# A change to a kernel

A Trainium2 kernel in raw Bass. Each change is traced through the code before it is run; then its result is given, and at the end why.

## The inputs

From the reference program:

~~~python
D_MODEL = 1024
BATCH = 1
SEQ = 256
DEPTH = 1
DEC_BATCH = 8
DEC_SEQ = 1
PAST_LEN = 2048
PAGE_SIZE = 128
D_RNN = D_MODEL
RNN_HEADS = 16
RNN_BLOCK = D_RNN // RNN_HEADS
CONV_W = 4
RG_C = 8.0
SSD_EXPAND = 2
D_INNER = SSD_EXPAND * D_MODEL
SSD_HEAD_DIM = 64
SSD_HEADS = D_INNER // SSD_HEAD_DIM
SSD_GROUPS = 4
HEADS_PER_GROUP = SSD_HEADS // SSD_GROUPS
D_STATE = 128
SSD_CONV_DIM = D_INNER + 2 * SSD_GROUPS * D_STATE
CHUNK = 128
N_EXPERTS = 32
TOP_K = 4
D_EXPERT = D_MODEL
SWIGLU_LIMIT = 7.0
SWIGLU_ALPHA = 1.702
EXPERT_BLOCK = 128
EPS = 1e-6
IN_SPLITS = (D_RNN,
             2 * D_RNN,
             2 * D_RNN + D_INNER,
             2 * D_RNN + D_INNER + SSD_CONV_DIM,
             2 * D_RNN + D_INNER + SSD_CONV_DIM + SSD_HEADS,
             2 * D_RNN + D_INNER + SSD_CONV_DIM + SSD_HEADS + D_MODEL)
N_IN = IN_SPLITS[-1] + D_MODEL
kernel_name = 'hybrid_rglru_ssd_moe_step'
~~~

The reference program's inputs, by name, type and shape:

~~~text
x_prompt: float32 [1, 256, 1024]
x_sample: float32 [8, 1, 1024]
state_lru_conv: float32 [1, 8, 3, 1024]
state_lru_h: float32 [1, 8, 1024]
state_ssd_conv: float32 [1, 8, 3, 3072]
state_ssd: float32 [1, 8, 32, 64, 128]
norm_mix: float32 [1, 1024]
w_in: float32 [1, 1024, 9248]
conv_lru_w: float32 [1, 4, 1024]
conv_lru_b: float32 [1, 1024]
w_rg: float32 [1, 16, 64, 64]
b_rg: float32 [1, 16, 64]
w_ig: float32 [1, 16, 64, 64]
b_ig: float32 [1, 16, 64]
lam: float32 [1, 1024]
w_proj_a: float32 [1, 1024, 1024]
conv_ssd_w: float32 [1, 4, 3072]
conv_ssd_b: float32 [1, 3072]
dt_bias: float32 [1, 32]
a_log: float32 [1, 32]
d_skip: float32 [1, 32]
ssd_norm: float32 [1, 2048]
w_proj_b: float32 [1, 2048, 1024]
w_out: float32 [1, 1024, 1024]
norm_ffn: float32 [1, 1024]
w_router: float32 [1, 1024, 32]
b_router: float32 [1, 32]
w_gate_up: float32 [1, 32, 1024, 2048]
b_gate_up: float32 [1, 32, 2048]
w_down: float32 [1, 32, 1024, 1024]
b_down: float32 [1, 32, 1024]
norm_final: float32 [1024]
~~~

## The kernel

This version passes the check below. Parts that the changes do not touch are left out, as marked.

~~~python
from contextlib import ExitStack
import concourse.bass as bass
from concourse import mybir
from concourse.alu_op_type import AluOpType as ALU
ACT = mybir.ActivationFunctionType
F32 = mybir.dt.float32
U32 = mybir.dt.uint32
I32 = mybir.dt.int32
AXX = mybir.AxisListType.X
P = 128
D = 1024
KT = D // P
# ... lines 13 to 20 left out
HEADS, HD, GROUPS, NS = 32, 64, 4, 128
HPG = HEADS // GROUPS
E, TOPK, SLOTS = 32, 4, 64
# ... lines 24 to 27 left out
NCONV = 32
GATE, Z, GA, GB, NPLAIN = 0, 8, 24, 32, 40
# ... lines 30 to 32 left out
FILLED = sum(map(len, FILL))
SLOT = 2048
NSLOT = 12
WIDE = 2 * SLOT
MSLOT = 8
ROUND = 2
QUADS = E // 4
QUAD = 4 * SLOTS
PAIR = 2 * SLOTS
PAIRS = E // 2
CHUNKS = 12
WARM = 14
def build(nc, a):
    with ExitStack() as ctx:
# ... lines 47 to 50 left out
        ring = sb("ring", [P, NSLOT * SLOT])
        pc_t = sb("plain_conv", [P, (NPLAIN + NCONV) * NT])
        plain_t, conv_t = pc_t[:, 0:NPLAIN * NT], pc_t[:, NPLAIN * NT:(NPLAIN + NCONV) * NT]
        xT_t = sb("xT", [P, KT * NT])
        exn_t = sb("exn", [P, SLOT + KT * NT])
        ex_t, xnT_t = exn_t[:, 0:SLOT], exn_t[:, SLOT:SLOT + KT * NT]
        ident = sb("ident", [P, P])
        ones = sb("ones", [P, P])
        before = sb("before", [P, P])
# ... lines 60 to 67 left out
        plain = plain_t[:, :].rearrange("p (t n) -> p t n", n=NT)
# ... lines 69 to 71 left out
        stream = [ring[:, s * SLOT:(s + 1) * SLOT] for s in range(NSLOT)]
        wide = [ring[:, s * WIDE:(s + 1) * WIDE] for s in range(6)]
        wide += [exn_t[:, 0:WIDE], pc_t[:, NPLAIN * NT - SLOT:NPLAIN * NT + SLOT]]
        A0 = 4 * SLOT
# ... lines 76 to 79 left out
        x_sq = [arena(T0, D), arena(T0 + D, D), arena(T0 + 2 * D, D)]
        x_diag = arena(T0 + 3 * D, 3 * P).rearrange("p (t n) -> p t n", n=P)
        rows_c = arena(T0 + 3 * D + 3 * P, P)
        ssq0, rms0 = small[:, 136:139], small[:, 140:143]
        lru = [arena(T0 + i * KT * NT, KT * NT).rearrange("p (t n) -> p t n", n=NT) for i in range(3)]
        x_rows = plain_t[:, 0:3 * D].rearrange("p (t d) -> p t d", d=D)
        hist_rows = plain_t[:, 3 * D:7 * D]
        rows_a = plain_t[:, 7 * D:7 * D + P]
        rows_b = plain_t[:, 7 * D + P:7 * D + 2 * P]
        h0_rows = plain_t[:, 7 * D + 2 * P:8 * D + 2 * P]
        gw = plain_t[:, GB * NT:GB * NT + 16 * P].rearrange("p (g t c) -> p g t c", g=2, t=KT)
        b_rg, b_ig, lam = vec[:, 0:8], vec[:, 8:16], vec[:, 16:24]
        ssd_norm, n_ffn, n_mix, dskip = vec[:, 24:40], vec[:, 40:48], vec[:, 48:56], vec[:, 56:72]
        sp4, sp8n = vec[:, 72:80], vec[:, 80:88]
        lt = [small[:, 8 * i:8 * i + 8] for i in range(5)]
        h0T = small[:, 64:128].rearrange("p (t b) -> p t b", b=TS)
        dsk = small[:, 128:130]
        dt_b, a_log, a_neg = hv[:, 0:1], hv[:, 1:2], hv[:, 2:3]
        xd = arena(0, 2 * 2048).rearrange("p (c h q) -> p c h q", c=2, h=HEADS)
        b_tok = arena(4096, 1024).rearrange("p (c g n) -> p c g n", c=2, g=GROUPS)
        s0T = arena(5120, 2048)
        fin_st = arena(7168, 1024).rearrange("p (r t n) -> p r t n", r=2, t=4)
        m_dec = [arena(o, 1024).rearrange("p (h q) -> p h q", h=HPG) for o in (8192, T0 + 5248)]
        yT = arena(T0, 16 * NT).rearrange("p (t n) -> p t n", n=NT)
        c_dec = [arena(o, 1024).rearrange("p (h q) -> p h q", h=HPG) for o in (T0 + 4224, 4096)]
        xw = [arena(o, 1536).rearrange("p (w h q) -> p w h q", w=3, h=HPG) for o in (T0 + 5248, T0)]
        cb = plain_t[:, GA * NT:GA * NT + 1024].rearrange("p (c g q) -> p c g q", c=2, g=GROUPS)
        hist_out = plain_t[:, Z * NT:Z * NT + 4096]
        h_out_t = plain_t[:, GB * NT:GB * NT + 1024]
        tok = small[:, 384:512].rearrange("p (w h) -> p w h", w=4)
        last = small[:, 512:576].rearrange("p (c h) -> p c h", c=2)
        wdec = small[:, 576:672].rearrange("p (w h) -> p w h", w=3)
        tmp_s = small[:, 192:384]
        dtw = [lru[i // 4][0:HEADS, i % 4 * 2, :] for i in range(8)]
        rstd = rstd_t[:, :].rearrange("p (w n) -> p w n", n=NT)
        dtT, acT, daT = rstd[0:HEADS, 1, :], rstd[0:HEADS, 2, :], rstd[0:HEADS, 3, :]
        diag = hv[:, 0:64]
        st = [v.rearrange("p (l n) -> p l n", n=NS)
              for v in (conv_t[:, LX * NT:LX * NT + 2048], arena(0, 2048), arena(2048, 2048), arena(T0 + 4224, 2048))]
        early_st = arena(5120, 2048).rearrange("p (l n) -> p l n", n=NS)
        def outer_of(i):
            return outer[0 if i < 2 else i % 2]
        outer = [v.rearrange("p (l n) -> p l n", n=NS) for v in (ex_t[:, :], arena(4096, 2048))]
        bc_rows = plain_t[:, GA * NT + 1024:GA * NT + 2048]
        bc = [v.rearrange("p (b w n) -> p b w n", b=4, w=2) for v in (conv_t[:, BT * NT:BT * NT + 1024], arena(7168, 1024))]
        dt_s, da_s = rstd[:, 0, 0:TS], rstd[:, 0, TS:2 * TS]
        y_s = rstd[:, 0, 16:144].rearrange("p (l b) -> p l b", b=TS)
        x_s = small[:, 256:384].rearrange("p (l b) -> p l b", b=TS)
        xds = small[:, 256:384].rearrange("p (t b) -> p t b", b=TS)
        ys = small[:, 0:128].rearrange("p (t b) -> p t b", b=TS)
# ... lines 130 to 136 stand in the diff
        n_final = conv_t[:, 5 * D + PAIR + E + 2:6 * D + PAIR + E + 2]
        squares = ring[:, 0:3 * D].rearrange("p (t d) -> p t d", t=3)
        at = [6 * D + PAIR + E + 2]
        def scratch(*shape):
            size = 1
            for n in shape:
                size *= n
            v = conv_t[:, at[0]:at[0] + size]
            at[0] += size
            assert at[0] <= NCONV * NT
            if len(shape) == 1:
                return v
            names = "abc"[:len(shape)]
            return v.rearrange(f"p ({' '.join(names)}) -> p {' '.join(names)}", **dict(zip(names, shape)))
        logits, mark = scratch(3, E), scratch(3, E)
        slot_of = scratch(3, E + 2)
        top, top_i, top_f = scratch(3, 8), scratch(3, 8).bitcast(U32), scratch(3, TOPK)
        hot = scratch(3, TOPK, E)
        tmp_e, tmp_g, gates = scratch(E), scratch(3, E), scratch(3, E)
        gates_e = scratch(3, E)
        steps_f, rstd_u, gate_sum, ssq_p = scratch(MAXP), scratch(3), scratch(3), scratch(3)
        pg = rstd_t[:, 0:3 * P].rearrange("p (t w s) -> p t w s", t=3, w=2)
        pgt = rstd_t[:, 3 * P:3 * P + NT]
        pick_e = conv_t[:, 5 * D:5 * D + PAIR].rearrange("p (w s) -> p w s", w=2)
# ... lines 161 to 167 stand in the diff
        b_router = small[:, 672:704]
        n_ffn_x = small[:, 704:712]
        column_of = small[:, 712:728].rearrange("p (g c) -> p g c", g=GROUPS)
        eps_col = small[:, 728:729]
        row_of = arena(6144, GROUPS * P).rearrange("p (g c) -> p g c", g=GROUPS)[0:GROUPS]
        y_rms = rstd[0:GROUPS, 0, :]
        ROWS = (P, P, TS)
        ac_dram = nc.dram_tensor("ac_dram", [HEADS, TP], F32, kind="Internal").ap()
        x_dram = nc.dram_tensor("x_dram", [HEADS * HD, TS], F32, kind="Internal").ap()
        y_dram = nc.dram_tensor("y_dram", [HEADS * HD, TS], F32, kind="Internal").ap()
        bc_dram = nc.dram_tensor("bc_dram", [TS, 2 * GROUPS * NS], F32, kind="Internal").ap()
        ps = [ctx.enter_context(nc.psum_tensor(f"bank{i}", [P, 512], F32)) for i in range(8)]
        uses = [(f"x{k}", "s") for k in range(4)] + [("vec", "v")] + [(f"x{k}", "s") for k in (4, 5)] + [("rs0", "v")]
        uses += [(f"x{k}", "s") for k in (6, 7)]
        uses += [("hist0", "v"), ("hist1", "v"), ("h0", "v"), ("dt", "v"), ("tok", "v")]
        uses += [(f"ho{q}", "s") for q in range(8)]
        uses += [(f"xs{c}{g}", "v") for c in range(2) for g in range(GROUPS)]
        uses += [(f"bt{c}", "s") for c in range(2)] + [(f"cb{c}", "s") for c in range(2)]
        uses += [("smp", "v"), ("bc0", "s"), ("bc1", "s")]
        uses += [(f"{r}{t}", "s") for t in range(KT) for r in ("rg", "ig")] + [(f"hl{q}", "s") for q in range(2)]
        for g in range(GROUPS):
            uses += [(f"s0{g}", "s"), (f"fs{g}", "s")]
        uses += [(f"y{c}{g}", "v") for c in range(2) for g in range(GROUPS)]
        uses += [("gn", "s")] + [(f"gb{g}", "v") for g in range(GROUPS)]
        index = {name: n for n, (name, _) in enumerate(uses)}
        assert len(index) == len(uses)
        nth = {name: sum(w == who for _, w in uses[:index[name]]) for name, who in uses}
        def bank(name):
            return ps[2 + index[name] % 6]
        filled, emptied = sem("psum_filled"), {"v": sem("psum_emptied_by_dve"), "s": sem("psum_emptied_by_act")}
        def open_bank(name):
            if index[name] >= 6:
                prev, who = uses[index[name] - 6]
                nc.tensor.wait_ge(emptied[who], nth[prev] + 1)
            return bank(name)
        def take_bank(eng, name):
            eng.wait_ge(filled, index[name] + 1)
# ... lines 205 to 211 stand in the diff
            pick_e_ready pick_ready sum_half rms_ready router_loaded sg_ready silu_done smp_ready sq_sum sqrt_done
            sq0_ready ssq0_set st_done u_ready u_filled u_taken usq_ready part_ready urms_ready rstd_ready ug_ready vec_loaded vec_set w_used wdec_exp wdec_in wr_scaled logits_filled rank0_filled rank0_taken rank12_filled total_filled
            pick0_ready nffx_loaded
            x_var x_diag xs_back xs_out xn_ready xt_filled xt_ready xw_ready y_copied y_final y_step y_stored ys_back ys_out
            ysq_ready ysum_ready ypair_ready columns_set rows_set yr_ready yz_ready z_silu""".split()
        S = {name: sem(name) for name in names}
        st_loaded, st_stored = [sem(f"st_loaded{i}") for i in range(4)], [sem(f"st_stored{i}") for i in range(4)]
        place = [(2, 1), (0, 1), (1, 1), (0, 2), (2, 2), (3, 1), (1, 2), (0, 3)]
        m_spread, c_spread = [sem(f"m_spread{i}") for i in range(2)], [sem(f"c_spread{i}") for i in range(2)]
        x_loaded = [sem(f"x_loaded{t}") for t in range(3)]
        bc_landed = [sem(f"bc_landed{i}") for i in range(2)]
# ... lines 223 to 229 stand in the diff
        p_rows = [ps[0:2], ps[2:4], ps[6:8]]
        p_gu = [ps[0:2], ps[2:4]]
        landed = [sem(f"stream_landed{i}") for i in range(4)]
        dve_step, pool_step = sem("dve_step"), sem("pool_step")
        def linker(eng, step):
            count = [0]
            def link(ins):
                count[0] += 1
                ins.then_inc(step, 1)
                eng.wait_ge(step, count[0])
            return link
        def mm(out, w, x, start, stop):
            return nc.tensor.matmul(out, w, x, start=start, stop=stop)
        block = ctx.enter_context(nc.Block())
        @block.sync
        def _(sp):
            sp.dma_start(x_rows[:, 0, :], a["x_prompt"][0, 0:P, :]).then_inc(x_loaded[0], 16)
            sp.dma_start(x_rows[0:TS, 2, :], a["x_sample"][:, 0, :]).then_inc(x_loaded[2], 16)
            for name, r, n in (("lam", 56, 8), ("ssd_norm", 64, 16)):
                sp.dma_start(rows_b[r:r + n, :], a[name].rearrange("o (t c) -> (o t) c", c=P)).then_inc(S["vec_loaded"], 16)
            for name, r in (("b_rg", 40), ("b_ig", 48)):
                sp.dma_start(rows_b[r:r + 8, :].rearrange("t (h j) -> t h j", h=2),
                              a[name][0].rearrange("(t h) j -> t h j", h=2)).then_inc(S["vec_loaded"], 16)
            sp.dma_start(dsk[0:16, :], a["d_skip"][0].rearrange("(t h) -> t h", h=2)).then_inc(S["dskip_loaded"], 16)
            w_in = a["w_in"][0].rearrange("(k p) c -> p k c", p=P)
            def load_small():
                sp.dma_start(dt_b, a["dt_bias"][0].rearrange("(h o) -> h o", o=1)).then_inc(S["heads_loaded"], 16)
                sp.dma_start(a_log, a["a_log"][0].rearrange("(h o) -> h o", o=1)).then_inc(S["heads_loaded"], 16)
                sp.dma_start(hist_rows[0:24, 0:3072], a["state_ssd_conv"][0].rearrange("b j c -> (b j) c")).then_inc(S["hist_loaded"], 16)
                sp.dma_start(hist_rows[0:24, 3072:4096], a["state_lru_conv"][0].rearrange("b j c -> (b j) c")).then_inc(S["hist_loaded"], 16)
                sp.dma_start(h0_rows[0:TS, :], a["state_lru_h"][0]).then_inc(S["hist_loaded"], 16)
                sp.dma_start(n_ffn_x.rearrange("p (k s) -> p k s", s=2),
                              a["norm_ffn"][0].rearrange("(k p s) -> p k s", p=P, s=2)).then_inc(S["nffx_loaded"], 16)
                sp.wait_ge(S["gates_zeroed"], 1)
                for w, name in enumerate(("w_rg", "w_ig")):
                    for h in range(2):
                        sp.dma_start(gw[64 * h:64 * h + 64, w, :, 64 * h:64 * h + 64],
                                      a[name][0].rearrange("(t h) i j -> h i t j", h=2)[h]).then_inc(S["gates_loaded"], 16)
                sp.dma_start(arena(T0 + 3 * KT * NT, KT * HEADS).rearrange("p (k c) -> p k c", k=KT),
                              a["w_in"][0].rearrange("(k p) c -> p k c", p=P)[:, :, DT_COL:DT_COL + HEADS]).then_inc(S["heads_loaded"], 16)
            free_at, tiles = [0] * 4, 0
            for col in W_COL:
                if col == W_COL[1]:
                    load_small()
                for s in range(4):
                    if free_at[s]:
                        sp.wait_ge(S["acc_ready"], free_at[s])
                    sp.dma_start(stream[s].rearrange("p (k c) -> p k c", k=KT),
                                 w_in[:, :, col + 256 * s:col + 256 * s + 256]).then_inc(landed[s], 16)
# ... lines 279 to 295 stand in the diff
                for c in range(D // width):
                    s = c % 4
                    sp.wait_ge(S["acc_ready"], free_at[s])
                    sp.dma_start(stream[s].rearrange("p (k c) -> p k c", k=k),
                                 wv[:, :, c * width:(c + 1) * width]).then_inc(landed[s], 16)
                    tiles += width // P
                    free_at[s] = tiles
                    if k == 2 * KT and c == 4:
                        sp.wait_ge(S["yz_ready"], GROUPS + 1)
# ... lines 305 to 339 stand in the diff
                for r in range(ROUND):
                    load_pair(ROUND * q + r, r, ROUND * q + r)
            for r in range(ROUND):
                load_pair(PAIRS - ROUND + r, r, PAIRS - ROUND + r, final=r == ROUND - 1)
            sp.wait_ge(S["passes_ready"], 1)
# ... lines 345 to 351 stand in the diff
                        load_pair(PAIRS * p + PAIRS - ROUND + r, r, PAIRS - ROUND + r, final=r == ROUND - 1)
            sp.wait_ge(S["out_ready"], 2)
            sp.dma_start(a["out_0"][0, 0:P, :], rows_out[:, 0, :]).then_inc(S["y_stored"], 16)
            sp.wait_ge(S["out_ready"], 4)
            sp.dma_start(a["out_0"][0, P:2 * P, :], rows_out[:, 1, :]).then_inc(S["y_stored"], 16)
            sp.wait_ge(S["out_ready"], 6)
            sp.dma_start(a["out_1"][:, 0, :], rows_out[0:TS, 2, :]).then_inc(S["y_stored"], 16)
            sp.wait_ge(S["y_stored"], 48)
        @block.gpsimd
        def _(pool):
            link = linker(pool, pool_step)
            nc.gpsimd.memset(ones[:, :], 1.0)
            link(nc.gpsimd.memset(ident[:, :], 0.0))
            nc.gpsimd.affine_select(out=ident[:, :], in_=ident[:, :], compare_op=ALU.not_equal, fill=1.0,
                                    base=0, pattern=[[-1, P]], channel_multiplier=1).then_inc(S["ident_set"], 1)
            nc.gpsimd.memset(gw, 0.0).then_inc(S["gates_zeroed"], 1)
            nc.gpsimd.memset(cmask[:, :], 0.0)
            link(nc.gpsimd.memset(before[:, :], 1.0))
            nc.gpsimd.affine_select(out=cmask[:, :], in_=cmask[:, :], compare_op=ALU.is_ge, fill=NEG,
                                    base=0, pattern=[[1, P]], channel_multiplier=-1)
            nc.gpsimd.affine_select(out=before[:, :], in_=before[:, :], compare_op=ALU.is_gt, fill=0.0,
                                    base=0, pattern=[[1, P]], channel_multiplier=-1)
            nc.gpsimd.iota(slot_no[:, :], pattern=[[1, (MAXP + 1) * SLOTS]], base=1, channel_multiplier=0,
                           allow_small_or_imprecise_dtypes=True)
            nc.gpsimd.iota(e_no[:, :], pattern=[[1, E]], base=0, channel_multiplier=0,
                           allow_small_or_imprecise_dtypes=True).then_inc(S["consts_set"], 1)
            def states(name, i):
                return a[name][0, i].rearrange("h (u l) n -> (h u) l n", u=P // HEADS)
            def state_of(i):
                return st[place[i][0]] if i else early_st
            def load_state(i):
                nc.gpsimd.dma_start(state_of(i), states("state_ssd", i)).then_inc(st_loaded[place[i][0]], 16)
            def store_state(i):
                pool.wait_ge(S["st_done"], i + 1)
                nc.gpsimd.dma_start(states("out_9", i), state_of(i)).then_inc(st_stored[place[i][0]], 16)
            def wait_stored(i):
                pool.wait_ge(st_stored[place[i][0]], 16 * place[i][1])
            def outer_product(i):
# ... lines 390 to 400 left out
            def load_bc(half):
                for g in range(GROUPS):
                    src = bc_dram[4 * half:4 * half + 4, :].rearrange("b (w g n) -> g b w n", w=2, g=GROUPS)[g]
                    nc.gpsimd.dma_start(bc[half][32 * g:32 * g + 32], src.unsqueeze(0).to_broadcast([32, 4, 2, NS])).then_inc(bc_landed[half], 16)
# ... lines 405 to 458 left out
        def _(act):
# ... lines 460 to 480 left out
            def take_tiles(first, end):
                for t in range(first, end):
# ... lines 483 to 497 left out
            act.wait_ge(S["dt_z"], 1)
            nc.scalar.activation(dtw[1], dtw[1], ACT.Exp, scale=-1.0).then_inc(S["dt_exp"], 1)
# ... lines 500 to 603 left out
            first = 48 + FILLED
            take_tiles(first, first + 2)
            outer_product(4)
            take_tiles(first + 2, first + 3)
            act.wait_ge(bc_landed[1], 64)
            outer_product(5)
            take_tiles(first + 3, first + 5)
            outer_product(6)
            take_tiles(first + 5, first + 7)
            outer_product(7)
            take_tiles(first + 7, first + 8)
            act.wait_ge(S["acc_emptied"], 56)
            nc.scalar.activation(plain[:, Z:Z + 16, :], plain[:, Z:Z + 16, :], ACT.Silu).then_inc(S["z_silu"], 1)
            take_tiles(first + 8, first + 9)
# ... lines 618 to 620 left out
            for g in range(GROUPS):
                square_gated((4 * g, 4 * g + 4), slice(0, TP), g + 1)
                if g % 2:
                    take_tiles(first + 9 + g // 2, first + 10 + g // 2)
            take_tiles(first + 11, 74)
            square_gated((0, 16), slice(TP, NT), GROUPS + 1)
# ... lines 627 to 634 left out
            act.dma_start(w_router, a["w_router"][0].rearrange("(k p) e -> p k e", p=P)).then_inc(S["router_loaded"], 16)
# ... lines 636 to 639 left out
            act.dma_start(y_out[0:E, :], a["b_down"][0]).then_inc(S["bias_loaded"], 16)
            def square_u(t, h):
                act.wait_ge(S["u_filled"], 3 * h + t + 1)
                nc.scalar.activation(u_junk[t][h][0:ROWS[t], :], p_u[t][h][0:ROWS[t], :], ACT.Square,
                                     accum_out=ssq_h[0:ROWS[t], t, h:h + 1]).then_inc(S["usq_ready"], 1)
            def root_u(t):
                act.wait_ge(S["part_ready"], t + 1)
                act.wait_ge(S["usq_ready"], 4 + t)
                nc.scalar.activation(ssq[0:ROWS[t], t:t + 1], ssq_h[0:ROWS[t], t, 1:2], ACT.Sqrt, bias=ssq_p[0:ROWS[t], t:t + 1],
                                     scale=1.0 / D).then_inc(S["urms_ready"], 1)
# ... lines 650 to 654 left out
            for h in range(2):
                for t, n in enumerate(ROWS):
                    act.wait_ge(S["rstd_ready"], t + 1)
                    nc.scalar.activation(u_tok[0:n, t, 512 * h:512 * h + 512], p_u[t][h][0:n, :], ACT.Copy,
# ... lines 659 to 682 left out
            nc.scalar.copy(y_out[:, 0:1], y_out[:, 0:1]).then_inc(S["y_copied"], 1)
            act.wait_ge(S["passes_ready"], 1)
            n_passes = act.value_load(passes[0:1, 0:1], min_val=1, max_val=MAXP)
            def take_pair(p, quad, u, r, final=False, first=False):
                i = PAIRS * p + 2 * quad + r
                g = QUADS * p + quad + 1
                if first:
# ... lines 690 to 699 left out
                if not (final and r):
                    if not final:
                        take_gathered(g, 1 - u, 2 * r)
                    take_hidden(2 * i + 1, 1)
                    if not final:
                        take_gathered(g, 1 - u, 2 * r + 1)
                    act.wait_ge(S["w_used"], CHUNKS * i + CHUNKS)
                    for h in range(2):
                        ins = nc.scalar.copy(y_out[:, 512 * h:512 * h + 512], p_y[h][:, :])
# ... lines 709 to 713 left out
                nc.scalar.copy(y_out[:, 0:512], p_y[0][:, :]).then_inc(S["y_half_copied"], 1)
            with act.Fori(0, n_passes) as p:
                with act.If(p > 0):
                    for b in range(2):
                        take_xt(QUADS * p, 0, b, p_first[b], True)
                take_pair(p, 0, 0, 0, first=True)
                take_pair(p, 0, 0, 1)
                with act.Fori(0, QUADS // 2 - 1) as q:
                    for u in range(2):
                        for r in range(ROUND):
                            take_pair(p, 2 * q + 1 + u, 1 - u, r)
                for r in range(ROUND):
                    take_pair(p, QUADS - 1, 1, r, True)
            def square_rows(t, h):
                n = ROWS[t]
                act.wait_ge(S["fin_filled"], 6 * n_passes + (3 * h + t))
                nc.scalar.activation(squares[0:n, t, 512 * h:512 * h + 512], p_rows[t][h][0:n, :],
                                     ACT.Square, accum_out=ssq_h[0:n, t, h:h + 1]).then_inc(S["sq_sum"], 1)
            def root_rows(t):
# ... lines 733 to 735 left out
                nc.scalar.activation(ssq[0:n, t:t + 1], ssq_h[0:n, t, 1:2], ACT.Sqrt, bias=ssq_p[0:n, t:t + 1],
                                     scale=1.0 / D).then_inc(S["fin_rms"], 1)
# ... lines 738 to 746 left out
        def _(pe):
            pe.wait_ge(S["ident_set"], 1)
            def turn(out, src, k):
                return nc.tensor.transpose(out, src, ident[0:k, 0:k])
# ... lines 751 to 775 left out
            def in_tile(g, t):
                slot, m = t // 2, t % 2
                if m == 0:
                    pe.wait_ge(landed[slot], 16 * g + 16)
                first = isinstance(g, int) and g == t == 0
                if not first:
                    pe.wait_ge(S["acc_emptied"], 8 * g + t - 1)
                for k in range(KT):
                    w = stream[slot][:, 256 * k + P * m:256 * k + P * m + P]
                    if first:
# ... lines 786 to 788 left out
            def in_groups(g0, n):
# ... lines 790 to 792 left out
                else:
                    with pe.Fori(g0, g0 + n) as g:
# ... lines 795 to 807 left out
            pe.wait_ge(S["dskip_spread"], 1)
# ... lines 809 to 819 left out
            for w, src in enumerate((dtT, dtT, acT, acT)):
                turn(b[:, HEADS * w:HEADS * w + HEADS], src[:, CHUNK * (w % 2):CHUNK * (w % 2) + CHUNK], HEADS)
# ... lines 822 to 840 left out
            for c in range(2):
                b = open_bank(f"cb{c}")
                for g in range(GROUPS):
                    w = slice(CHUNK * c, CHUNK * c + CHUNK)
                    ins = mm(b[:, P * g:P * g + P], conv[:, BT + g, w], conv[:, CT + g, w], True, True)
                ins.then_inc(filled, 1)
            pe.wait_ge(S["ex_set"], 1)
# ... lines 848 to 899 left out
            def project(g0, k_tiles, x_of, tiles0, first=0, end=8, ready=None):
                per = 16 // k_tiles
                for t in range(first, end):
# ... lines 903 to 910 left out
                    for k in range(k_tiles):
                        if t == 0 and ready:
                            pe.wait_ge(*ready(k))
                        width = SLOT // k_tiles
# ... lines 915 to 934 left out
            def logits_step(k):
                pe.wait_ge(S["acc2_emptied"], KT + k + 1)
                for t, n in enumerate(ROWS):
                    mm(p_logits[0:n, E * t:E * t + E], xT[:, k, P * t:P * t + n], w_router[:, k, :], False, False)
# ... lines 939 to 981 left out
            mm(p_total[:, 0:E], ones[:, :], mark[:, 0, :], True, False).then_inc(S["fin_filled"], 5)
            mm(p_total[:, 0:E], ones[:, :], mark[:, 1, :], False, False)
            mm(p_total[:, 0:E], ones[0:TS, :], mark[0:TS, 2, :], False, True).then_inc(S["total_filled"], 1)
            u_cols = u_tok.rearrange("p t (k i s) -> p t k s i", i=P, s=2)
            def gather_part(out, c, t):
                return mm(out, u_cols[0:ROWS[t], t, c // 2, c % 2, :], pick[0:ROWS[t], t].rearrange("p w s -> p (w s)"), t == 0, t == 2)
            def gather(out, c):
                for t in range(3):
                    ins = gather_part(out[:, QUAD * (c % 2):QUAD * (c % 2) + QUAD], c, t)
                if c % 2:
                    ins.then_inc(S["xt_filled"], 1)
            def first_part(c, t):
                ins = gather_part(p_first[c // 2][c % 2][:, 0:QUAD], c, t)
                if t == 2 and c % 2:
                    ins.then_inc(S["xt_filled"], 1)
            pe.wait_ge(S["u_taken"], 4)
            for t in range(3):
                pe.wait_ge(S["pick0_ready"], t + 1)
                for c in range(4):
                    first_part(c, t)
            pe.wait_ge(S["passes_ready"], 1)
            n_passes = pe.value_load(passes[0:1, 0:1], min_val=1, max_val=MAXP)
            pe.wait_ge(S["u_taken"], 6)
            def turn_hidden(m):
                pe.wait_ge(S["ha_ready"], m + 1)
                cols = ha.rearrange("p (i s) -> p s i", s=4)
                for c in range(4):
                    ins = turn(p_ht[:, P * c:P * c + P], cols[:, c, :], P)
                ins.then_inc(S["ht_filled"], 1)
            def combine(i, c):
                pe.wait_ge(S["comb_emptied"], KT * i + c + 1)
                mm(p_comb[c % 2][:, 0:NT], y_out[:, P * c:P * c + P], pgt, True, True).then_inc(S["comb_filled"], 1)
            def turn_rest(t):
                n = ROWS[t]
                for h in range(2):
                    for c in range(4):
                        mm(p_rows[t][h][0:n, P * c:P * c + P], xT[:, 4 * h + c, P * t:P * t + n], ident[:, :], c == 0, False)
            def add_last(t, h):
                n = ROWS[t]
                mm(p_rows[t][h][0:n, :], pgt[:, P * t:P * t + n], y_out[:, 512 * h:512 * h + 512], False, True).then_inc(S["fin_filled"], 1)
# ... lines 1022 to 1035 stand in the diff
                        mm(p_gu[x][n // 2][SLOTS * (n % 2):SLOTS * (n % 2) + SLOTS, :],
                           pick_e[E * n:E * n + E, x, :], e_bias[E * n:E * n + E, :], True, False)
                def gate_up(x, kk):
                    w = arrived(4 * x + kk)
                    for k in (2 * kk, 2 * kk + 1):
                        for n in range(4):
                            o = 2 * D * (k % 2) + 512 * n
                            ins = mm(p_gu[x][n // 2][SLOTS * (n % 2):SLOTS * (n % 2) + SLOTS, :],
                                     xt_at(u, k, QUAD)[:, PAIR * r + SLOTS * x:PAIR * r + SLOTS * x + SLOTS],
                                     w[:, o:o + 512], False, k == KT - 1)
                    ins.then_inc(S["w_used"], 1)
                def down(kk):
                    w = [arrived(KT + 2 * kk + x) for x in range(2)]
                    for c in range(4):
                        for h in range(2):
                            for x in range(2):
                                ins = down_part(w[x], x, kk, c, h)
                                if c == 3 and h:
                                    ins.then_inc(S["w_used"], 1)
                def down_part(w, x, kk, c, h):
                    return mm(p_y[h][SLOTS * x:SLOTS * x + SLOTS, :], ht[:, x, c, SLOTS * kk:SLOTS * kk + SLOTS],
                              w[:, D * c + 512 * h:D * c + 512 * h + 512], kk == c == 0, kk == 1 and c == 3)
                def down_last():
                    for x in range(2):
                        w = arrived(KT + 2 + x)
                        for c in range(4):
                            ins = down_part(w, x, 1, c, 0)
                    ins.then_inc(S["y_half"], 1)
# ... lines 1064 to 1070 stand in the diff
                            pe.wait_ge(S["y_half_copied"], p + 1)
                            add_last(0, 0)
                    add_last(1, 0)
                    pe.wait_ge(S["y_copied"], i + 2)
                    add_last(0, 1)
                    add_last(1, 1)
                    add_last(2, 0)
                    add_last(2, 1)
                filled_by_now = 4 * g + 4 + (0 if final else 2 * r)
                pe.wait_ge(S["pick_e_ready"], i + 1)
                if not first:
                    pe.wait_ge(S["xt_ready"], filled_by_now)
                bias(0)
                for kk in range(4):
                    if first:
                        pe.wait_ge(S["xt_ready"], 4 * g + kk + 1)
                    gate_up(0, kk)
                    if first and kk < 2:
                        for c in (4 + 2 * kk, 5 + 2 * kk):
                            gather(p_first[2 + kk][0], c)
                    if first and kk == 1:
                        with pe.If(p < 1):
                            pe.wait_ge(S["gates_set"], 3)
                            for t, n in enumerate(ROWS):
                                ins = turn(p_pg[0:E, P * t:P * t + n], gates_e[0:n, t, :], n)
                            ins.then_inc(S["pg_filled"], 1)
                    if kk == (2 if first else 0):
                        pe.wait_ge(S["y_copied"], i + 1)
                        pe.wait_ge(S["pgt_ready"], i + 1)
                    if not first:
                        combine(i, 2 * kk)
                        combine(i, 2 * kk + 1)
                    elif kk >= 2:
                        for c in range(3 * kk - 6, 3 * kk - 3):
                            combine(i, c)
                bias(1)
                for kk in range(4):
                    gate_up(1, kk)
                    if first and kk == 0:
# ... lines 1110 to 1120 left out
                if not final:
# ... lines 1122 to 1137 left out
                if final and r:
# ... lines 1139 to 1141 left out
                if final and r:
# ... lines 1143 to 1145 left out
            with pe.Fori(0, n_passes) as p:
                with pe.If(p > 0):
                    pe.wait_ge(S["pick_ready"], QUADS * p)
                    pe.wait_ge(S["y_copied"], PAIRS * p + 1)
# ... lines 1150 to 1152 left out
                pair(p, 0, 0, 0, first=True)
                pair(p, 0, 0, 1)
                with pe.Fori(0, QUADS // 2 - 1) as q:
                    for u in range(2):
                        for r in range(ROUND):
                            pair(p, 2 * q + 1 + u, 1 - u, r)
                for r in range(ROUND):
                    pair(p, QUADS - 1, 1, r, True)
        @block.vector
        def _(dve):
# ... lines 1163 to 1178 left out
            done("x_var", V.tensor_scalar(rms0, ssq0, 1.0 / D, EPS, ALU.mult, ALU.add))
# ... lines 1180 to 1195 left out
            dve.wait_ge(S["dskip_loaded"], 16)
            done("dskip_spread", V.tensor_copy(rows_c[0:16, :].rearrange("t (h j) -> t h j", h=2),
# ... lines 1198 to 1212 left out
            done("ex_set", V.tensor_copy(ex, ident[0:HEADS, 0:HEADS].unsqueeze(2).to_broadcast([HEADS, HEADS, P // HEADS])))
# ... lines 1214 to 1256 left out
            done("dt_z", V.tensor_tensor(e, e, z, ALU.max))
            dve.wait_ge(S["dt_exp"], 1)
# ... lines 1259 to 1261 left out
            for c in range(2):
                w = slice(CHUNK * c, CHUNK * c + CHUNK)
# ... lines 1264 to 1281 left out
            for c in range(2):
                for g in range(GROUPS):
                    b = take_bank(dve, f"xs{c}{g}")
                    hs = slice(HPG * g, HPG * g + HPG)
# ... lines 1286 to 1324 left out
            for g in range(GROUPS):
                hs = slice(HPG * g, HPG * g + HPG)
# ... lines 1327 to 1331 left out
            def ssd(c):
# ... lines 1333 to 1341 left out
                for g in range(GROUPS):
# ... lines 1343 to 1356 left out
                    for j in range(4):
                        t = 4 * g + j
                        w = slice(CHUNK * c, CHUNK * c + CHUNK)
# ... lines 1360 to 1369 left out
            def gate_tiles(tiles, cols):
                w = slice(*tiles)
# ... lines 1372 to 1378 left out
            for g in range(GROUPS):
                gate_tiles((4 * g, 4 * g + 4), slice(0, TP))
# ... lines 1381 to 1386 left out
            gate_tiles((0, 16), slice(TP, NT))
# ... lines 1388 to 1408 left out
            def pick_tokens(p, quad):
                ins = V.tensor_tensor(pick, slot_no[:, bass.ds(SLOTS * p, SLOTS)].unsqueeze(1).unsqueeze(1).to_broadcast([P, 3, 4, SLOTS]),
                                      slot_of[:, :, bass.ds(4 * quad, 4)].unsqueeze(3).to_broadcast([P, 3, 4, SLOTS]), ALU.is_equal)
# ... lines 1412 to 1417 left out
            done("wr_scaled", V.tensor_tensor(w_router, w_router, n_ffn.unsqueeze(2).to_broadcast([P, KT, E]), ALU.mult))
# ... lines 1419 to 1426 left out
            V.memset(y_out[E:2 * E, :], 0.0)
            done("comb_emptied", V.memset(y_out[SLOTS:P, :], 0.0))
            done("comb_emptied", V.memset(pgt, 0.0))
            for t in range(KT):
                dve.wait_ge(S["acc_ready"], 88 + t + 1)
                V.tensor_tensor(xT[:, t, :], xT[:, t, :], ps[t % 2][:, 0:NT], ALU.add).then_inc(S["acc2_emptied"], 1)
                if t == KT - 2:
                    for w, n in enumerate(ROWS):
                        dve.wait_ge(S["usq_ready"], w + 1)
                        done("part_ready", V.tensor_scalar(ssq_p[0:n, w:w + 1], ssq_h[0:n, w, 0:1], 1.0 / D, EPS, ALU.mult, ALU.add))
# ... lines 1437 to 1445 left out
            def mark_tokens(t0, n):
                w = slice(t0, t0 + n)
# ... lines 1448 to 1492 left out
            def swiglu(i, x):
                m = 2 * i + x
                dve.wait_ge(S["w_used"], CHUNKS * i + 4 * (x + 1))
# ... lines 1496 to 1503 left out
            with dve.Fori(0, n_passes) as p:
                def work(quad, r, final=False):
                    j = ROUND * quad + r
                    i = PAIRS * p + j
                    if r == 0:
                        dve.wait_ge(S["xt_filled"], 4 * (QUADS * p + quad) + 4)
                        pick_tokens(p + 1 if final else p, 0 if final else quad + 1)
# ... lines 1511 to 1519 left out
                    pick_experts(0 if final and r else j + 1)
                    if final and r:
                        dve.wait_ge(S["w_used"], CHUNKS * i + CHUNKS)
                        done("y_copied", V.tensor_copy(y_out[:, 512:D], p_y[1][:, :]))
                with dve.Fori(0, QUADS - 1) as q:
                    for r in range(ROUND):
                        work(q, r)
                work(QUADS - 1, 0, True)
                work(QUADS - 1, 1, True)
            def half_sum(t):
                n = ROWS[t]
                dve.wait_ge(S["sq_sum"], (1, 2, 5)[t])
                done("sum_half", V.tensor_scalar(ssq_p[0:n, t:t + 1], ssq_h[0:n, t, 0:1], 1.0 / D, EPS, ALU.mult, ALU.add))
            def scale_rows(t):
                n = ROWS[t]
                dve.wait_ge(S["fin_rms"], t + 1)
                done("scale_ready", V.reciprocal(ssq[0:n, t:t + 1], ssq[0:n, t:t + 1]))
                dve.wait_ge(S["scale_ready"], t + 1)
                for h in range(2):
                    w = slice(512 * h, 512 * h + 512)
                    done("out_ready", V.scalar_tensor_tensor(out=rows_out[0:n, t, w], in0=p_rows[t][h][0:n, :], scalar=ssq[0:n, t:t + 1],
                                                             in1=n_final[0:n, w], op0=ALU.mult, op1=ALU.mult))
            dve.wait_ge(S["final_loaded"], 16)
# ... lines 1543 to 1548 left out
_INS = ['x_prompt', 'x_sample', 'state_lru_conv', 'state_lru_h', 'state_ssd_conv', 'state_ssd', 'norm_mix', 'w_in',
        'conv_lru_w', 'conv_lru_b', 'w_rg', 'b_rg', 'w_ig', 'b_ig', 'lam', 'w_proj_a', 'conv_ssd_w', 'conv_ssd_b',
        'dt_bias', 'a_log', 'd_skip', 'ssd_norm', 'w_proj_b', 'w_out', 'norm_ffn', 'w_router', 'b_router',
        'w_gate_up', 'b_gate_up', 'w_down', 'b_down', 'norm_final']
_CONV = 3072
_OUTS = [(1, TP, D), (TS, 1, D), (1, 1, HIST, D), (1, 1, D), (1, 1, HIST, _CONV), (1, 1, HEADS, HD, NS),
         (1, TS, HIST, D), (1, TS, D), (1, TS, HIST, _CONV), (1, TS, HEADS, HD, NS)]
# ... lines 1556 to 1571 left out
~~~

## The check

Each version is built for the chip and then run in the instruction-level simulator with its race detector on. The run must end, and the outputs must be finite and agree with the reference within bounds. A version can fail by a data race, a semaphore race, a deadlock, NaN or inf, wrong values, a read of memory that it has not written, or a refusal by the build. The simulator fills memory that was never written with NaN and refuses most reads of bytes that still belong to an earlier tile. The race detector takes semaphore waits and drains, with what follows from them, as order. Queue order serves between TensorE's matmuls and transposes, except in the row-tile case below; on another engine it does not order a compute instruction's write after an earlier compute instruction's read, whatever the distance. It also counts as data races, when nothing orders them, two engines on one PSUM bank and 32-partition quadrant, reads included; two matmuls from different row tiles of one tiling mode into one bank and quadrant; and two Pool instructions in which different Q7 cores both read or both write the same 16 partitions, the cores being counted from each operand's start partition. A wait on an engine's compute instruction covers its earlier compute instructions. Most reads of SBUF or PSUM bytes last written under another tensor's name are refused, padding included.

## Change 1, to the kernel above

~~~diff
--- before.py
+++ after.py
@@ -130,7 +130,8 @@
         e_bias = plain_t[:, 0:512]
         g1, u1, sg, ha = (plain_t[:, 512 * i:512 * i + 512] for i in range(1, 5))
         ht = plain_t[:, 2560:3584].rearrange("p (w c s) -> p w c s", w=2, c=4)
-        y_out = plain_t[:, 3584:4608]
+        y_out = plain_t[:, 4608:5632]
+        lead = plain_t[:, 512:512 + WIDE]
         pick = plain_t[:, 6656:6656 + 3 * QUAD].rearrange("p (t w s) -> p t w s", t=3, w=4)
         u_tok = conv_t[:, SLOT:SLOT + 3 * D].rearrange("p (t d) -> p t d", t=3)
         rows_out = u_tok
@@ -161,7 +162,7 @@
         one_of = conv_t[:, 5 * D + PAIR:5 * D + PAIR + E + 2]
         most, passes_f, passes = scratch(1), scratch(1), scratch(1).bitcast(I32)
         ssq, ssq_h = scratch(3), scratch(3, 2)
-        xt_halves = [[plain_t[:, 4608:5632], plain_t[:, 5632:6656]], [plain_t[:, 7424:8448], scratch(1024)]]
+        xt_halves = [[plain_t[:, 7424:8448], plain_t[:, 5632:6656]], [plain_t[:, 3584:4608], scratch(1024)]]
         def xt_at(u, c, n):
             return xt_halves[u][c // 4][:, QUAD * (c % 4):QUAD * (c % 4) + n]
         w_router = plain_t[:, 3 * D:3 * D + KT * E].rearrange("p (k e) -> p k e", k=KT)
@@ -205,7 +206,7 @@
             return bank(name)
         names = """a_ready scale_ready y_half y_half_copied ac_stored acc2_emptied acc_emptied acc_ready bc_stored bias_loaded cdec_exp
             cdec_ready comb_emptied comb_filled consts_set conv_done conv_step da_exp dec_exp dec_in diag_ready
-            dskip_loaded dskip_spread dt_exp dt_z ex_set fin_filled fin_rms final_loaded half0_landed half1_landed fs_stored0 fs_stored1
+            dskip_loaded dskip_spread dt_exp dt_z ex_set fin_filled fin_rms final_loaded lead_landed half0_landed half1_landed fs_stored0 fs_stored1
             g1_ready ga_ready gated_ready gates_exp gates_in gates_loaded gates_set gates_zeroed gu_emptied h_ready
             ha_ready heads_loaded hist_loaded hist_stored hl_stored ht_filled ht_ready ident_set lam_abs lam_exp
             m_ready mark_ready merged_ready out_ready outer_ready passes_ready pg_filled pg_marked pg_ready pgt_ready
@@ -223,7 +224,7 @@
         w_landed = [sem(f"w_landed{i}") for i in range(MSLOT)]
         p_comb = ps[6:8]
         p_u = [[ps[2], ps[6]], [ps[3], ps[7]], [ps[4], ps[0]]]
-        u_junk = [[plain_t[:, o:o + 512] for o in pair] for pair in ((512, 1536), (1024, 2048), (2560, 4608))]
+        u_junk = [[u_tok[:, t, 512 * h:512 * h + 512] for h in range(2)] for t in range(3)]
         p_logits, p_rank0, p_rank12, p_total = ps[5], ps[1], ps[2], ps[1]
         p_first = [[ps[3], ps[4]], [ps[5], ps[6]], [ps[2], ps[2]], [ps[3], ps[3]]]
         p_xt, p_y, p_ht, p_pg = ps[0:4], ps[4:6], ps[6], ps[7]
@@ -279,17 +280,19 @@
                     tiles += 2
                     free_at[s] = tiles
             w_gu, w_dn = a["w_gate_up"][0], a["w_down"][0]
-            def load_chunk(j, c, slot):
+            def chunk_rows(j, c):
                 if c < KT:
                     k = c % 4
-                    src = w_gu[2 * j + c // 4, 2 * P * k:2 * P * k + 2 * P, :].rearrange("(p s) n -> p (s n)", s=2)
-                else:
-                    k = (c - KT) // 2
-                    src = w_dn[2 * j + c % 2, 4 * P * k:4 * P * k + 4 * P, :].rearrange("(p s) n -> p (s n)", s=4)
-                sp.dma_start(wide[slot], src).then_inc(w_landed[slot], 16)
-            def load_half(c, s):
-                src = w_gu[c // 4, 2 * P * (c % 4):2 * P * (c % 4) + 2 * P, :].rearrange("(p s) n -> p s n", s=2)[:, s, :]
-                sp.dma_start(wide[c][:, SLOT * s:SLOT * s + SLOT], src).then_inc(w_landed[c], 16)
+                    return w_gu[2 * j + c // 4, 2 * P * k:2 * P * k + 2 * P, :].rearrange("(p s) n -> p (s n)", s=2)
+                k = (c - KT) // 2
+                return w_dn[2 * j + c % 2, 4 * P * k:4 * P * k + 4 * P, :].rearrange("(p s) n -> p (s n)", s=4)
+            def load_chunk(j, c, slot):
+                sp.dma_start(wide[slot], chunk_rows(j, c)).then_inc(w_landed[slot], 16)
+            def load_lead(j):
+                sp.dma_start(lead, chunk_rows(j, 0)).then_inc(S["lead_landed"], 16)
+            def load_half(slot, s):
+                w = slice(SLOT * s, SLOT * s + SLOT)
+                sp.dma_start(wide[slot][:, w], chunk_rows(0, slot + 1)[:, w]).then_inc(w_landed[slot], 16)
             for w, k in ((a["w_proj_a"], KT), (a["w_proj_b"], 2 * KT), (a["w_out"], KT)):
                 width = SLOT // k
                 wv = w[0].rearrange("(k p) c -> p k c", p=P)
@@ -305,35 +308,41 @@
                         sp.wait_ge(filled, index["gb3"] + 1)
                         for n in range(4):
                             sp.wait_ge(st_stored[n], (48, 32, 32, 16)[n])
-                        for chunk in (2, 3):
-                            load_chunk(0, chunk, chunk)
+                        for slot in (2, 3):
+                            load_chunk(0, slot + 1, slot)
                         load_half(7, 1)
                         load_half(6, 0)
+                    if k == 2 * KT and c == 6:
+                        load_lead(0)
             sp.wait_ge(S["acc_ready"], 88)
-            for c in (4, 5):
-                load_chunk(0, c, c)
+            for slot in (4, 5):
+                load_chunk(0, slot + 1, slot)
             sp.wait_ge(S["merged_ready"], KT)
             load_half(7, 0)
             load_half(6, 1)
             for c in range(2):
                 sp.wait_ge(S["acc_ready"], free_at[2 * c + 1])
-                load_chunk(0, c, c)
+                load_chunk(0, c + 1, c)
             def load_down_half(j, x, h):
-                slot = MSLOT - 2 + x
+                slot = (ROUND * CHUNKS - 3 + x) % MSLOT
                 src = w_dn[2 * j + x, 4 * P:8 * P, :].rearrange("(p s) n -> p s n", s=4)[:, :, 512 * h:512 * h + 512]
                 sp.dma_start(wide[slot].rearrange("p (s n) -> p s n", s=4)[:, :, 512 * h:512 * h + 512],
                              src).then_inc(S[f"half{x}_landed"] if h else w_landed[slot], 16)
-            def load_pair(i, r, j, first=0, final=False):
+            def load_pair(i, r, j, first=0, final=False, leads=False):
                 for c in range(first, CHUNKS):
+                    if leads and c == 0:
+                        sp.wait_ge(S["w_used"], CHUNKS * i)
+                        load_lead(j)
+                        continue
                     sp.wait_ge(S["w_used"], CHUNKS * i + (c + 1 - MSLOT))
                     if final and c >= CHUNKS - 2:
                         load_down_half(j, c + 2 - CHUNKS, 0)
                     else:
-                        load_chunk(j, c, (CHUNKS * r + c) % MSLOT)
+                        load_chunk(j, c, (CHUNKS * r + c - 1) % MSLOT)
                 if final:
                     for x in range(2):
                         load_down_half(j, x, 1)
-            load_pair(0, 0, 0, first=MSLOT)
+            load_pair(0, 0, 0, first=MSLOT + 1)
             sp.dma_start(n_final, a["norm_final"].rearrange("(o d) -> o d", o=1).to_broadcast([P, D])).then_inc(S["final_loaded"], 16)
             load_pair(1, 1, 1)
             with sp.Fori(1, PAIRS // ROUND - 1) as q:
@@ -345,7 +354,9 @@
             n_passes = sp.value_load(passes[0:1, 0:1], min_val=1, max_val=MAXP)
             with sp.If(n_passes > 1):
                 with sp.Fori(1, n_passes) as p:
-                    with sp.Fori(0, PAIRS // ROUND - 1) as q:
+                    for r in range(ROUND):
+                        load_pair(PAIRS * p + r, r, r, leads=r == 0)
+                    with sp.Fori(1, PAIRS // ROUND - 1) as q:
                         for r in range(ROUND):
                             load_pair(PAIRS * p + ROUND * q + r, r, ROUND * q + r)
                     for r in range(ROUND):
@@ -1022,14 +1033,15 @@
             def pair(p, quad, u, r, final=False, first=False):
                 i = PAIRS * p + ROUND * quad + r
                 g = QUADS * p + quad
-                def chunk(c):
-                    n = CHUNKS * r + c
-                    rounds = ROUND * CHUNKS // MSLOT
-                    extra = 16 if n % MSLOT >= 6 else 0
-                    return n % MSLOT, 16 * rounds * g + 16 * (n // MSLOT + 1) + extra
                 def arrived(c):
-                    slot, landed_by = chunk(c)
-                    pe.wait_ge(w_landed[slot], landed_by)
+                    if first and c == 0:
+                        pe.wait_ge(S["lead_landed"], 16 * p + 16)
+                        return lead
+                    n = CHUNKS * r + c - 1
+                    slot, rounds = n % MSLOT, ROUND * CHUNKS // MSLOT
+                    per_pass = rounds * QUADS - (1 if slot == MSLOT - 1 else 0)
+                    halves = 1 if slot >= 6 else 0
+                    pe.wait_ge(w_landed[slot], 16 * per_pass * p + 16 * rounds * quad + 16 * (n // MSLOT + 1 + halves))
                     return wide[slot]
                 def bias(x):
                     for n in range(4):
@@ -1064,7 +1076,7 @@
                     for x in range(2):
                         pe.wait_ge(S[f"half{x}_landed"], 16 * p + 16)
                         for c in range(4):
-                            ins = down_part(wide[MSLOT - 2 + x], x, 1, c, 1)
+                            ins = down_part(wide[(ROUND * CHUNKS - 3 + x) % MSLOT], x, 1, c, 1)
                         ins.then_inc(S["w_used"], 1)
                         if x == 0:
                             pe.wait_ge(S["pgt_ready"], i + 2)
~~~

### Trace

1. The hunks in order.
 - y_out moves from plain_t 3584:4608 to 4608:5632; new `lead = plain_t[:, 512:512 + WIDE]`, columns 512 to 4608.
 - xt_halves: u=0 half 0 moves from 4608:5632 to 7424:8448; u=1 half 0 moves from 7424:8448 to 3584:4608.
 - New semaphore lead_landed.
 - u_junk moves from plain_t pieces into u_tok (conv_t).
 - chunk_rows, load_lead and load_half are rewritten; slots 0 to 7 now take chunks 1 to 8.
 - The initial loads shift by one; load_lead(0) is issued at c == 6 of w_proj_b.
 - load_down_half uses slot (21 + x) % 8, giving 5 and 6; load_pair gains leads.
 - Passes after the first peel q = 0.
 - pair's arrived has new counts; the final half uses slots 5 and 6.

2. Slot arithmetic. A quad has 24 chunks, n' = 12r + c - 1 from -1 to 22. On the first quad n' = -1 is the lead, and later r = 0, c = 0 gives n' = -1, slot 7 by Python modulo. `load_chunk(j, c, (CHUNKS * r + c - 1) % MSLOT)` agrees with the reader: -1 % 8 = 7, and -1 // 8 = -1. Slot 7 in quad 0 receives n' = 7 and 15; n' = 23 is the next quad's -1.

3. Does the expected count hold for slot 7? In pass 0, quad 0, n' = 7 arrives as two halves, 32. `16 * (n // MSLOT + 1 + halves)` = 16*(0+1+1) = 32. n' = 15 gives 48. Quad 1, c = 0: 48 + 16*(-1+1+1) = 64, the fourth increment. Quad 1, n' = 7: 48+32 = 80. This matches. At quad 7, n' = 15: 336+48 = 384. Total 1 + 3*8 - 1 = 24 increments of 16 = 384, with no extra for a final half in slot 7. Per pass, 24 - 1 = 23; pass 1, n' = 7 expects 368+32 = 400 = 384+16. Correct.

4. Slot 6: n' = 6, 14, 22. In quad 0, 32, 48, 64; per quad 3. The last quad's n' = 22 is c = 11, r = 1, the second down half: its h = 0 half increments w_landed[6] once, its h = 1 half increments half1_landed. Total 25 per first pass, then 24 per pass; the formula has 384p + 32 for pass 1's first, equal to 400+16 = 416. It holds. Slot 5: n' = 5, 13, 21; c = 10 of r = 1 is n' = 21, slot 5. Counts are 16, 32, 48. The final load slot is (24 - 3 + x) % 8 = 5, 6. It agrees.

5. Reuse distance: `sp.wait_ge(S["w_used"], CHUNKS * i + (c + 1 - MSLOT))`. Chunk c takes the slot of global chunk c - 8, which is used when w_used reaches 12i + c - 8 + 1. For pair 0, c = 9, n' = 8, slot 0, held chunk 1: use count 2 = 9+1-8. Correct. The down phase increments twice only at c == 3 of both x, in order x = 0 then 1; both reads precede sufficiently, since each increment follows its own last read. In later passes, c = 1 of pair 0 takes slot 0, whose previous tenant is n' = 16 of the previous quad, c = 5 of r = 1, the chunk eight places earlier once the lead is excluded? Global index 12i + 1 with slot (n') 0; previous quad's n' = 16 is global 12i - 24 + 17 = 12i - 7. Required w_used 12i - 6 = 12i + (1+1-8). Correct. Slot 7 at c = 8: previous tenant n' = 15, global 12i - 8, long free.

6. Lead overwriting in later passes. load_lead waits for w_used 12i, meaning all of the previous pass is used. But lead covers plain_t 512:4608: g1, u1, sg, ha (512:2560), ht (2560:3584), and xt_halves[1][0] (3584:4608). g1 to ht are written by pair activity in each pass. Are they all done reading at w_used 12i? The final down of r = 1 increments w_used in `down_last` by y_half and then by the two remaining loops; ht's reads precede the last increments on TensorE. ha is read by transposes before ht. g1, u1 and sg are consumed before ha. xt_halves[1] is read by gate_up of the last quad, u = 1, before. This closes for the DMA's start.

7. Writes after it: does anything write lead's bytes before lead is read in chunk 0? Chunk 0 is read by gate_up(0, 0). g1 writing needs w_used 12i + 4. xt_halves[1][0], 3584:4608, is written when quad 1's X is gathered, during quad 0 by `take_gathered(g, 1 - u, 2 * r)` following the first pair's gate work. In the left-out lines take_gathered needs xt_filled from the gathers; TensorE issues those gathers in pair later than gate_up(0,0), as the printed order after `if not final:` follows bias(1). Since u=0 half 0 is first written before, and at 7424:8448, it does not meet lead.

8. First use: what lives in 512:4608 when load_lead(0) is issued? In SP's order it follows the c = 6 load of w_proj_b, after the c == 4 waits `yz_ready >= GROUPS + 1` and gb3 filled and st_stored. plain is t-indexed, NT = 264 (TP 256 + TS 8). Columns 512:4608 are tiles 1.9 to 17.5: GATE 0..7 (0:2112), Z 8..23 (2112:6336). Z is read by gate_tiles; yz_ready 5 presumably follows all gates including `gate_tiles((0, 16), slice(TP, NT))`. The GATE tiles are the LRU gate, consumed in the proj_a input, merged earlier. hist_out is plain_t Z*NT:+4096 = 2112:6208, an output staging stored by DMA: hist_stored. Its order is earlier than Z's production or later? That depends on left-out lines.

9. w_router is plain_t 3*D = 3072 : 3072 + 256 = 3328. This lies inside lead, 512:4608. Who writes it and when is it read? `act.dma_start(w_router, a["w_router"][0]...)` on ACT, after square_gated; then DVE scales it in place (`wr_scaled`), and TensorE reads it in logits_step(k), after `acc2_emptied` KT + k + 1, which is during or after the w_out project. logits_step's matmul is `mm(p_logits..., xT[:, k, ...], w_router[:, k, :], False, False)`. load_lead(0) is issued at c = 6 of w_proj_b, before w_out runs. Was w_router's definition line printed as unchanged? It appears as context at the foot of the xt_halves hunk: `w_router = plain_t[:, 3 * D:3 * D + KT * E]`. So lead's DMA writes 3072:3328 with gate weights, and ACT's DMA writes the same bytes.

10. Does another line place one after the other? Could D in this expression differ? D = 1024, E = 32, KT = 8, so 3072:3328; lead reaches 512 + 4096 = 4608. They overlap in full. Does load_lead(0) wait for the router's use? Its waits on SP up to then are yz_ready 5, filled gb3, st_stored and acc_ready for the stream slots. None concerns wr_scaled or logits_filled. Does the router's DMA wait on lead_landed? The printed waits of lead_landed are only in pair's arrived on TensorE. The router's load waits lie in omitted lines, but no printed hunk adds one there, and the omitted lines cannot name lead_landed because the before version lacks it and they are untouched.

11. Could the order still follow? The final need is contradictory: chunk 0 must remain in lead until gate_up(0, 0), which needs xt_ready and comes after logits. Whichever of the two DMAs lands second, one content is lost: router last leaves lead's 3072:3328 holding scaled router weights; lead last corrupts router logits. The two DMAs, on SP and ACT, are unordered by any semaphore; the Trainium skill states that DMAs from separate issuers run on the same engines and are not ordered short of a completion semaphore.

12. Other tenants: `y_out` at 4608:5632 receives b_down by ACT DMA and memsets, in old half-0 space; lead's end 4608 touches it not. e_bias is 0:512. u_junk in u_tok: square_u writes u_tok and the later Copy with `rstd_ready` overwrites the same piece, on ACT with rstd_ready derived from usq_ready through DVE, so order follows.

13. Forecast: the slot counts close, but `lead` contains w_router, live from its ACT load until the logits. The detector should meet two unordered writes, or the lead's write against DVE's in-place scaling or TensorE's router reads, before wrong expert choice appears at the outputs. A data race is the first expected failure; wrong values would follow from the same overlap.

Verdict before the run: it fails with a data race (chance of passing: 4 in 100).

### Result

The version failed with a data race.

~~~text
RaceCondition: Single-core race (core 0)
WRITE(plain_conv) without proper synchronization with prior op WRITE(plain_conv) that updates router_loaded to 16, but this WRITE only waited on router_loaded >= 0. Both are SDMA packets (numbered per (queue, engine) ring, over the whole run, in the order their producers registered them): prior is packets on HWDGE queue of Activation (qActDynamicHW) engines 0,1,2,3,4,5,6,7,8,9,10,11,12,13,14,15 (#20 on engine 0); current is packets on HWDGE queue of SP (qSPDynamicHW) engines 0,1,2,3,4,5,6,7,8,9,10,11,12,13,14,15 (#69 on engine 0): different DMA queues, and nothing but a waited semaphore orders [cut]
Prior Instruction I-1555 : ACT DMACopy out=[dt.float32@plain_conv_set+3072:[[19008, 128], [32, 8], [1, 32]]] in=[dt.float32@in_w_router_set:[[32, 128], [4096, 8], [1, 32]]] queue=qActDynamicHW mode=Copy oob_is_err=True cce_op=AluOpType.bypass single_packet=False ant_dge_precooked=True  update:S[router_loaded]+=16
Current Instruction I-171 :  SP DMACopy out=[dt.float32@plain_conv_set+512:[[19008, 128], [1, 4096]]] in=[dt.float32@in_w_gate_up_set:[[4096, 128], [1, 4096]]] queue=qSPDynamicHW mode=Copy oob_is_err=True cce_op=AluOpType.bypass single_packet=False ant_dge_precooked=True  update:S[lead_landed]+=16
~~~

## Trying a fix

Steps 9 to 11 found it: the Activation packets (#20, I-1555, `router_loaded`) write `w_router` at offset 3072, and the SP packets (#69, I-171, `lead_landed`) write 4096 columns from offset 512. The printed message is cut after "orders". Both contents must live until their reads, so `w_router` needs bytes outside `lead`.

~~~diff
--- before.py
+++ after.py
@@ -166,5 +166,5 @@
         def xt_at(u, c, n):
             return xt_halves[u][c // 4][:, QUAD * (c % 4):QUAD * (c % 4) + n]
-        w_router = plain_t[:, 3 * D:3 * D + KT * E].rearrange("p (k e) -> p k e", k=KT)
+        w_router = plain_t[:, 5632:5632 + KT * E].rearrange("p (k e) -> p k e", k=KT)
         b_router = small[:, 672:704]
         n_ffn_x = small[:, 704:712]
~~~

Columns 5632:5888 lie in Z, past `lead` and `y_out`, and are likely free at the router's load, which follows `square_gated` with `GROUPS + 1`. Their next tenant, `xt_halves[0][1]`, takes gathers that TensorE issues after the logits, so `xt_filled` covers those reads. The count of bytes is unchanged. The main risk is a hidden fault: GATE's last readers under `lead`, or `u_junk` now writing `u_tok` early, both resting on left-out lines. Chance of passing: 77 in 100.

The patched version passed the check.

The run confirms that moving `w_router` to columns 5632:5888 ends the race, though not on a chip. The patch cures the fault: each load has its own bytes, with no wait added and the early `lead` kept. That Z is free at the router's load, and that the writers of `xt_halves[0][1]` wait on `xt_filled`, both rest on left-out lines; the pass supports both. No run tested the moves of `u_junk` and `y_out` alone.

## Why change 1 failed

The deciding rule comes from the message, that only a waited semaphore orders different DMA queues; the Trainium skill's DMA page agrees. Before change 1, the printed lines sent no early weight DMA there: `w_router` shared columns with `ht`, a later tenant. A chip would be harmed: whichever load lands last overwrites the other's bytes in 3072:3328, and DVE's in-place scaling of `w_router` would also alter the lead if the lead had landed by then.

The trace in hindsight. The forecast was right. Step 9 decided it, by recomputing 3072:3328 inside 512:4608; step 10 found no wait on SP for the router's load, which the message confirms. Its list of SP's waits leaves out `gates_zeroed` in `load_small`, which does not order the two loads. Step 6 is false in "increments w_used in `down_last` by y_half": the first loop over `x` in `down_last` raises only `y_half`, and the two rounds of its later loop over `x` raise `w_used`, once each. Step 5 is wrong in "once the lead is excluded": the eight places from 12i - 7 to 12i + 1 count the lead, which is 12i. The slot counts of steps 3 and 4 (384, 400, 416) recount correctly. Step 7 rested on left-out gather lines, step 8 on a presumption about `yz_ready` and on unseen `hist_out` ordering. The patched version keeps the lead and the slot rotation, so the check accepts both.

To carry over. When a change prefetches into a buffer carved from a shared tensor, list every view whose columns fall in the new range, including ones the diff leaves untouched, and check that a waited semaphore, or another order that holds between the two, keeps each view's lifetime apart from that of the prefetched data, from the start of its load to its last read. Where the two lifetimes must overlap, give each its own bytes.
